# A change to a kernel

A Trainium2 kernel in Tile. Each change is traced through the code before it is run; then its result is given, and at the end why.

## The inputs

From the reference program:

~~~python
D_MODEL = 1024
BATCH = 1
SEQ = 256
DEPTH = 2
GRID_W = 64
CTX_LEN = 256
HEAD_DIM = 64
NA_HEADS = 8
NA_WIDTH = NA_HEADS * HEAD_DIM
NA_WIN_ROWS = 8
NA_WIN_COLS = 16
NA_QBLOCK_COLS = 16
NA_KBLOCK_COLS = 2 * NA_WIN_COLS
LRU_WIDTH = D_MODEL // 2
LRU_BLOCKS = 8
LRU_BLOCK = LRU_WIDTH // LRU_BLOCKS
LRU_CONV_W = 4
LRU_C = 8.0
MIX_WIDTH = NA_WIDTH + LRU_WIDTH
MIX_IN_WIDTH = 3 * NA_WIDTH + 2 * LRU_WIDTH
FNET_GROUPS = 4
N_EXPERTS = 16
N_EXPERT_GROUPS = 4
EXPERTS_PER_GROUP = N_EXPERTS // N_EXPERT_GROUPS
TOP_K = 2
D_FF_EXPERT = 512
N_EVEN_LAYERS = (DEPTH + 1) // 2
N_ODD_LAYERS = DEPTH // 2
RMS_EPS = 1e-6
MASK_VALUE = -1e30
kernel_name = "hybrid_na_rglru_fnet_grouped_moe"
~~~

The reference program's inputs, by name, type and shape:

~~~text
x: float32 [1, 256, 1024]
c: float32 [1, 1024]
ctx: float32 [1, 256, 1024]
c_ctx: float32 [1024]
ada_w: float32 [2, 1024, 6144]
ada_b: float32 [2, 6144]
norm_mix: float32 [2, 1024]
norm_ffn: float32 [2, 1024]
mix_w_in: float32 [1, 1024, 2560]
mix_w_out: float32 [1, 1024, 1024]
na_q_norm: float32 [1, 64]
na_k_norm: float32 [1, 64]
na_rpb: float32 [1, 8, 15, 31]
lru_conv_w: float32 [1, 4, 512]
lru_conv_b: float32 [1, 512]
lru_gate_r_w: float32 [1, 2, 8, 64, 64]
lru_gate_r_b: float32 [1, 2, 512]
lru_gate_i_w: float32 [1, 2, 8, 64, 64]
lru_gate_i_b: float32 [1, 2, 512]
lru_lambda: float32 [1, 2, 512]
fnet_w_out: float32 [1, 1024, 1024]
router_w: float32 [1024, 16]
router_bias: float32 [16]
moe_w_gate: float32 [2, 16, 1024, 512]
moe_w_up: float32 [2, 16, 1024, 512]
moe_w_down: float32 [2, 16, 512, 1024]
~~~

## The kernel

This version passes the check below. Parts that the changes do not touch are left out, as marked.

~~~python
from collections import deque
from contextlib import ExitStack, nullcontext
import concourse.bass as bass
import concourse.tile as tile
from concourse import mybir
from concourse._compat import with_exitstack
F32 = mybir.dt.float32
F32R = mybir.dt.float32r
BF16 = mybir.dt.bfloat16
I32 = mybir.dt.int32
AF = mybir.ActivationFunctionType
ALU = mybir.AluOpType
AX = mybir.AxisListType
D = 1024
T = 256
NH = 8
NE = 16
CAP = 64
EPS = 1e-6
NEG = 1e30
NSLOT = 16
PRI = 50
LOW = 60
ADA = [(0, 4), (0, 5), (0, 6), (0, 7), (0, 8), (0, 9), (1, 0), (1, 2), (1, 1), (1, 3), (1, 6)]
ON_PE = (2, 3, 9)
# ... lines 26 to 28 left out
ORDER = 'aaQBaaGaaaVpoaaaa'
EK = 'vgvgvggv'
EQ = 'vggvggvv'
EG = 'gggggvgv'
EV = 'vgvvggvv'
EO = 'vvvgvggvvgvvgvvg'
EF = 'vvggggvggvvggvgg'
W_K = ('31130222', '00133332', '03020224')
W_Q = ('01113011', '11312604')
W_G = ('32333144', '30245330')
W_V = ('32302246', '10113150')
W_A = ('0004010431', '0120140124')
W_P = '12462755'
HALVES = (0, 512, 1024)
CUTS = (0, 256, 512, 768, 1024)
class Chunk:
    def __init__(self, stream, name, src, by_cols=False):
        self.stream = stream
        self.name = name
        self.by_cols = by_cols
        self.src = [src[i] for i in range(2)]
        self.n = src.shape[2]
    def part(self, i):
        return self.stream.where[self.name, i][1]
    def ready(self, i):
        return (self.name, i) in self.stream.where
    def __getitem__(self, index):
        _, k, *cols = index
        if self.by_cols:
            c, = cols
            i, n = c.start // 512, c.start // 512 * 512
            return self.part(i)[:, k, c.start - n:c.stop - n]
        i, k = divmod(k, self.n)
        return self.part(i)[(slice(None), k, *cols)]
    def done(self, i):
        self.stream.give(self.keep(i))
    def used(self, k):
        if (k + 1) % self.n == 0:
            self.done(k // self.n)
    def keep(self, i):
        return self.stream.where.pop((self.name, i))[0]
class Stream:
    def __init__(self, nc, pool, n):
        self.nc = nc
        self.pool = pool
        self.free = deque(range(n))
        self.items = deque()
        self.where = {}
        self.chunks = {}
    def chunk(self, name, *spec):
        self.chunks[name] = Chunk(self, name, *spec)
        return self.chunks[name]
    def add(self, items):
        for it in items:
            self.items.extend([(it, 0), (it, 1)] if isinstance(it, Chunk) else [it])
    def tile(self, s, name, dt=F32):
        return self.pool.tile([128, 2048], dt, tag=f"slot{s}", name=name)
    def alloc(self, chunk, i):
        s = self.free.popleft()
        self.where[chunk.name, i] = s, self.tile(s, f"slot{s}").rearrange("p (k f) -> p k f", k=chunk.n)
    def pump(self):
        while self.items:
            c, i, *cols = self.items[0]
            if not isinstance(c, Chunk):
                self.nc.sync.dma_start(out=c, in_=i)
            elif c.ready(i) or self.free:
                if not c.ready(i):
                    self.alloc(c, i)
                sl = (slice(None), slice(None), *cols)
                self.nc.sync.dma_start(out=c.part(i)[sl], in_=c.src[i][sl])
            else:
                break
            self.items.popleft()
    def get(self, name):
        return self.chunks[name]
    def take(self):
        return self.free.popleft()
    def give(self, s):
        self.free.append(s)
        self.pump()
# ... lines 109 to 130 left out
):
    nc = tc.nc
    ve, ac, te, gp = nc.vector, nc.scalar, nc.tensor, nc.gpsimd
    ENG = {"v": ve, "g": gp}
    const = ctx.enter_context(tc.tile_pool(name="const", bufs=1))
    slots = ctx.enter_context(tc.tile_pool(name="slots", bufs=1))
    data = ctx.enter_context(tc.tile_pool(name="data", bufs=1))
    tiny = ctx.enter_context(tc.tile_pool(name="tiny", bufs=1))
    ps = ctx.enter_context(tc.tile_pool(name="ps", bufs=4, space=bass.MemoryType.PSUM))
    def acc(name="acc"):
        return ps.tile([128, 512], F32, tag="acc", name=name)
    def wps(name="w"):
        return ps.tile([128, 512], F32, tag="w", name=name, bufs=3)
    def gps(name="g"):
        return ps.tile([128, 512], F32, tag="g", name=name, bufs=1)
    def buf(name, tag, size, bufs):
        return data.tile([128, size], F32, tag=tag, name=name, bufs=bufs)
    def t8k(name):
        return buf(name, "t8k", 2048, 2)
    def t4k(name):
        return buf(name, "t4k", 1024, 4)
    def t2k(name):
        return buf(name, "t2k", 520, 4)
    def t1k(name):
        return buf(name, "t1k", 256, 2)
    def a8(name, shape):
        return data.tile(shape, F32, tag="a8", name=name)
    def b8(name, shape):
        return data.tile(shape, F32, tag="b8", name=name)
    def tn(shape, name, dt=F32, bufs=1):
        return tiny.tile(shape, dt, tag=name, name=name, bufs=bufs)
    st = Stream(nc, slots, NSLOT)
    def ada_item(l, j):
        return st.chunk(("a", l, j), ada_w[l, j])
    def win_item(i):
        return st.chunk(("win", i), w_in[i])
    def exp_items(l):
# ... lines 168 to 171 left out
        for n, p in order:
            pair = [st.chunk((n, l, e), {"g": moe_g, "u": moe_u, "d": moe_d}[n][l, e], n == "d")
                    for e in (2 * p, 2 * p + 1)]
            if (l, n, p) == (1, "d", 7):
                r += [(c, a // 512, slice(a % 512, a % 512 + b - a)) for a, b in zip(CUTS, CUTS[1:]) for c in pair]
            else:
                r += [(c, i) for i in range(2) for c in pair]
        return r
    WQ, WK, WV, WXB, WGB = range(5)
    s_h = [st.take() for _ in range(4)]
    smA = data.tile([94, 128], F32, tag="t1k", name="smA", bufs=2)
    smB = data.tile([96, 128], F32, tag="t1k", name="smB", bufs=2)
    cst = const.tile([128, 352], F32, name="cst")
    rw = const.tile([128, 8, 32], F32, name="rw")
    rb = const.tile([128, NE], F32, name="rb")
# ... lines 187 to 194 left out
    xt = data.tile([128, 2, D], F32, tag="x", name="xt")
# ... lines 196 to 202 left out
    def load_ada(ks):
        c = slice(ks[0] % 4 * 128, ks[-1] % 4 * 128 + 128)
        for j in (ks[0] // 4, 2 + ks[0] // 4):
            for i in range(2):
                nc.sync.dma_start(out=a_s[j].part(i)[:, :, c], in_=a_s[j].src[i][:, :, c])
    def load_wx(k):
        i, k = divmod(k, 4)
        nc.sync.dma_start(out=Wx.part(i)[:, k:k + 2], in_=Wx.src[i][:, k:k + 2])
# ... lines 211 to 222 left out
    cols = const.tile([128, 190], F32, name="cols")
# ... lines 224 to 237 left out
    sc32 = const.tile([128, 8, 32], F32, name="sc32")
    gp.memset(sc32, 0.0)
    ac.activation(sc32[:, :, 0:2], cols[:, 0:16].rearrange("p (k s) -> p k s", s=2), AF.Silu)
    qn8 = const.tile([128, 1], F32, name="qn8")
    ve.tensor_scalar(qn8, qn, 0.125, None, op0=ALU.mult)
    eps = const.tile([128, 1], F32, name="eps")
    ve.memset(eps, EPS)
    junk = const.tile([128, 1], F32, name="junk")
    cnt = const.tile([128, 2, 128], BF16, name="cnt")
    before = t1k("before")[:, 0:128]
# ... lines 248 to 250 left out
    modc = [const.tile([128, 48], F32, name=f"modc{l}") for l in range(2)]
    modx = const.tile([128, 16], F32, name="modx")
    a_col = {}
    def table(f, dep):
        return ac.activation(junk, dep, f, scale=0.0, bias=eps)
    def ada_te(l, parts, with_ctx=False, ps_=gps, after=None, used=None):
# ... lines 257 to 264 left out
        r = t1k("gvr")
        with tc.issue_after(after.ins) if after else nullcontext():
            ac.activation(r[0:m, 0:128], p[0:m, 0:128], AF.Copy)
        te.transpose(p[:, 128:128 + m], r[0:m, 0:128], ident[0:m, 0:m])
        def finish():
            q = 0
            while q < len(parts):
                o, n = parts[q][2], 1
                while q + n < len(parts) and parts[q + n][2] == o + n:
                    n += 1
                for first, dst in ((128, modc[l]), (129, modx))[:2 if with_ctx else 1]:
                    e = first + 32 * (q + n - 1) + 1
                    ve.tensor_tensor(dst[:, o:o + n], p[:, first + 32 * q:e:32], ada_b[l][:, o:o + n], op=ALU.add)
                q += n
        return finish
    def ada_pe(l, j, ps_=gps, after=None):
        W = st.get(("a", l, j))
        return ada_te(l, [(W, q * 128, 4 * j + q) for q in range(4)], ps_=ps_, after=after, used=W.used)
    def ada_step(l, j):
        while not st.get(("a", l, j)).ready(1):
            yield
        finish = ada_pe(l, j)
        yield
        finish()
        yield
    def ada_ve(l, j):
        W = st.get(("a", l, j))
        while not W.ready(0):
            yield
        r = buf("gva", "gva", 512, 1)
        with tc.high_priority(-LOW):
            ve.tensor_scalar(r, W[:, 0], sc32[:, 0, 0:1], None, op0=ALU.mult)
        yield
        for k in range(1, 8):
            while k == 4 and not W.ready(1):
                yield
            with tc.high_priority(-LOW):
                ve.scalar_tensor_tensor(r, W[:, k], sc32[:, k, 0:1], r, op0=ALU.mult, op1=ALU.add)
            W.used(k)
# ... lines 304 to 311 left out
    def split(dst_h, src, dst_l, eng):
        ac.activation(dst_h, src, AF.Copy)
        eng.tensor_tensor(dst_l, src, dst_h.bitcast(F32), op=ALU.subtract)
    def split_w(W, eng=gp):
        t = t4k("wp").bitcast(F32R)
        h, lo = t[:, 0:512], t[:, 512:1024]
        with tc.high_priority(PRI):
            split(h, W, lo, eng)
        return h, lo
    def mm3(p, lhs, rhs, start, stop):
        te.matmul(out=p, lhsT=lhs[0], rhs=rhs[0], start=start, stop=False)
        te.matmul(out=p, lhsT=lhs[0], rhs=rhs[1], start=False, stop=False)
        te.matmul(out=p, lhsT=lhs[1], rhs=rhs[0], start=False, stop=stop)
    def scale_col(name, mod, o, gain, s=slice(0, 8)):
        if name not in a_col:
            a_col[name] = const.tile([128, 8], F32, name=name)
        ve.scalar_tensor_tensor(a_col[name][:, s], mod[:, o + s.start:o + s.stop], 1.0, gain[:, s],
                                op0=ALU.add, op1=ALU.mult)
        return a_col[name]
    def gate_rows(l, o):
        dg = t4k("dg")
        dv = dg.rearrange("p (k c) -> p k c", k=8)
        gp.tensor_tensor(dv, ident[:, None, :].to_broadcast([128, 8, 128]),
                         modc[l][:, o:o + 8, None].to_broadcast([128, 8, 128]), op=ALU.mult)
        g = data.tile([128, D], F32, tag="gate", name="gate")
        for h in range(2):
            p = wps("gb")
            te.matmul(out=p, lhsT=ones, rhs=dg[:, h * 512:(h + 1) * 512], start=True, stop=True)
            ac.activation(g[:, h * 512:(h + 1) * 512], p, AF.Copy)
        return g
    def rms_scale(src, dst, tb):
        ss = tn([128, 1], "ss", bufs=2)
        jk = t2k("jk")[:, 0:512].bitcast(BF16)
        ac.activation(jk, src[:, tb], AF.Square, accum_out=ss)
        rs = tn([128, 1], "rs", bufs=2)
        ac.activation(rs, ss, AF.Sqrt, scale=1.0 / D, bias=eps)
        ve.reciprocal(rs, rs)
        return ve.tensor_scalar(dst[:, tb], src[:, tb], rs, None, op0=ALU.mult)
    class Task:
        def __init__(self, *gens):
            self.gens = deque(gens)
        def __call__(self, n=1):
            while n > 0 and self.gens:
                if next(self.gens[0], self) is self:
                    self.gens.popleft()
                else:
                    n -= 1
            return not self.gens
    neg = tn([128, 8], "sp0")
    ve.tensor_scalar(neg, lam, -1.0, 0.0, op0=ALU.mult, op1=ALU.max)
    z = tn([128, 8], "sp1")
    def softplus_exp():
        ac.activation(z, lam, AF.Abs)
        ac.activation(z, z, AF.Exp, scale=-1.0)
    table(AF.Sqrt, sc32[:, 0, 0:1])
    spm8 = const.tile([128, 8], F32, name="spm8")
    sp4 = const.tile([128, 8], F32, name="sp4c")
# ... lines 369 to 385 left out
    h4 = [st.tile(s, "h", F32R).rearrange("p (k t) -> p k t", k=4) for s in s_h]
# ... lines 387 to 393 left out
    def transposed(k):
        p = wps("tp")
        for i in range(4):
            src = xn if i < 2 else xc
            te.transpose(p[:, i * 128:(i + 1) * 128], src[:, i % 2, k * 128:(k + 1) * 128], ident)
        return p
# ... lines 400 to 412 left out
    def rows(p, w, nt, k):
        for t in range(nt):
            c = slice(t * 128, (t + 1) * 128)
            mm3(p[t], (hH[k][:, c], hL[k][:, c]), w, k == 0, k == 7)
    def channels(p, w, n, k):
        for b in range(4):
            c = slice(b * 128, (b + 1) * 128)
            first, last = (True, True) if n == 512 else (b % 2 == 0, b % 2 == 1)
            mm3(p[b], (w[0][:, c], w[1][:, c]), (hH[k][:, 0:n], hL[k][:, 0:n]), k == 0 and first, k == 7 and last)
    xp = [acc("xb") for _ in range(4)]
    def ada_first(ks):
        ada_te(0, [(a_s[j], k % 4 * 128, 4 * j + k % 4) for j in (ks[0] // 4, 2 + ks[0] // 4) for k in ks], True)()
# ... lines 425 to 440 left out
    bg = [st.tile(s, "bg") for s in s_bg]
# ... lines 442 to 449 left out
    for c in ORDER:
        st.add(named[c] if c in named else [ada_item(*next(ada))])
    st.add([(rw, router_w), (rb, router_b[None, :].to_broadcast([128, NE]))])
    st.add([ada_item(*a) for n in FILL0 for a in n])
# ... lines 454 to 460 left out
    kT, qg = (st.tile(s, "kq") for s in s_kq)
# ... lines 462 to 474 left out
    def convolution():
        for cb in range(4):
            xv = xvs[cb]
            o = xcT[:, cb].rearrange("p (s t) -> p s t", s=2)
            ve.tensor_scalar(o, xv[:, :, 0:256], conv_w[:, cb:cb + 1], conv_b[:, cb:cb + 1], op0=ALU.mult, op1=ALU.add)
            for tap in range(1, 4):
                c = tap * 4 + cb
                ve.scalar_tensor_tensor(o, xv[:, :, tap:tap + 256], conv_w[:, c:c + 1], o, op0=ALU.mult, op1=ALU.add)
            yield
    def gemm(W, step, on):
        w = {k: split_w(W[:, k], ENG[on[k]]) for k in range(2)}
        for k in range(8):
            if k + 2 < 8:
                w[k + 2] = split_w(W[:, k + 2], ENG[on[k + 2]])
                W.used(k + 2)
            step(w.pop(k), k)
            yield
    def evacuate(ps_, dsts):
        with tc.high_priority(PRI):
            for t, (p, dst) in enumerate(zip(ps_, dsts)):
                if t % 2:
                    ve.tensor_copy(dst, p)
                else:
                    ac.activation(dst, p, AF.Copy)
    def head_norm(ps_, dstT, gain):
# ... lines 500 to 519 left out
    yl = data.tile([128, D], F32, tag="gate", name="yl")
    yv = yl.rearrange("p (b t) -> p b t", b=4)
    class Recurrence:
        def __init__(self, d):
            self.d = d
# ... lines 525 to 537 left out
        def scan(self):
            d, R, I = self.d, self.R, self.I
            A = b8("A", [128, 4, 512])
# ... lines 541 to 558 left out
            for cb in range(4):
                h = A[:, cb]
                if d == 0:
                    ve.tensor_tensor_scan(h[:, 256:512], R[:, cb, 256:512], I[:, cb, 256:512], 0.0,
                                          op0=ALU.mult, op1=ALU.add)
                    ve.tensor_tensor_scan(yv[:, cb], R[:, cb, 0:256], I[:, cb, 0:256], h[:, 511:512],
                                          op0=ALU.mult, op1=ALU.add)
                else:
                    ve.tensor_tensor_scan(h[:, ::-1], R[:, cb, ::-1], I[:, cb, ::-1], 0.0, op0=ALU.mult, op1=ALU.add)
                    ve.tensor_tensor(yv[:, cb], yv[:, cb], h[:, 0:256], op=ALU.add)
# ... lines 569 to 573 left out
    scan = [Task(r.scan()) for r in rec]
    side = Task(*[(ada_step if i in ON_PE else ada_ve)(*a) for i, a in enumerate(ADA)])
    for n, _ in enumerate(gemm(st.get(("win", WK)), lambda w, k: rows(kp, w, 4, k), EK)):
        conv(int(W_K[2][n]))
# ... lines 578 to 616 left out
    def cat_rec():
        for b in range(4):
            gp.tensor_tensor(yv[:, b], gT[:, b], yv[:, b], op=ALU.mult)
            split(catH[:, 4 + b], yv[:, b], catL[:, 4 + b], gp)
            yield
    units = [(h, tb) for h in range(NH) for tb in range(2)]
    s_of, P_of, PT_of = {}, {}, {}
    def scores(u):
        h, tb = units[u]
        r = slice(64 * (h % 2), 64 * (h % 2) + 64)
        s_of[u] = s = wps("s")
        te.matmul(out=s, lhsT=qT[r, h // 2, tb * 128:(tb + 1) * 128], rhs=kT[r, h // 2, :], start=True, stop=True)
    def softmax(u):
        h, tb = units[u]
        s = s_of.pop(u)
        sl = s[:, 0:256].rearrange("p (m c) -> p m c", m=4)
        ve.tensor_tensor(sl, sl, bias_t[h // 4][:, h % 4, 2 - 2 * tb:6 - 2 * tb, :], op=ALU.add)
        mx = tn([128, 1], "mx", bufs=4)
        ve.tensor_reduce(mx, s, axis=AX.X, op=ALU.max, negate=True)
        P = t2k("P")[:, 0:512]
        sm = tn([128, 1], "sm", bufs=4)
        ac.activation(P, s, AF.Exp, bias=mx, accum_out=sm)
        P_of[u] = P, sm
    def probs(u):
        P, sm = P_of[u]
        ve.reciprocal(sm, sm)
        ve.tensor_scalar(P, P, sm, None, op0=ALU.mult)
    def probs_t(u):
        h, tb = units[u]
        if tb == 0:
            PT_of[h] = t4k("PT").rearrange("p (c t) -> p c t", c=4)
        P, _ = P_of.pop(u)
        w = wps("pt")
        for c in range(4):
            te.transpose(w[:, c * 128:(c + 1) * 128], P[:, c * 128:(c + 1) * 128], ident)
        ac.activation(PT_of[h][:, :, tb * 128:(tb + 1) * 128], w.rearrange("p (c t) -> p c t", c=4), AF.Copy)
    def weighted(h):
        av = gps("av")
        for c in range(4):
            for i in range(2):
                te.matmul(out=av[64 * i:64 * i + 64, 0:256], lhsT=v[:, c, (h + i) * 64:(h + i + 1) * 64],
                          rhs=PT_of[h + i][:, c], start=(c == 0), stop=(c == 3))
        split(catH[:, h // 2], av[:, 0:256], catL[:, h // 2], ve)
    def attention():
        n = len(units)
        for u in range(n + 4):
# ... lines 663 to 673 left out
            if 0 <= u - 3 < n:
                probs_t(u - 3)
            if u >= 4 and (u - 4) % 4 == 3:
                weighted(units[u - 4][0] - 1)
            yield
    def add_gated(p, gate, tb, c, eng=ve):
        n = c.stop - c.start
        m = t2k("gm")
        ve.tensor_tensor(m[:, 0:n], p, gate[:, c], op=ALU.mult)
        eng.tensor_tensor(xt[:, tb, c], xt[:, tb, c], m[:, 0:n], op=ALU.add)
    def project(srcH, srcL, W, order, on):
        p = [acc("mix") for _ in range(4)]
        steps = [(k, h) for k in order for h in range(2)]
        def piece(i):
            k, h = steps[i]
            r = split_w(W(k // 4)[:, k % 4, h * 512:(h + 1) * 512], ENG[on[i]])
            if h:
                W(k // 4).used(k % 4)
            return r
# ... lines 693 to 709 left out
    for n in range(10):
        if n < 2:
            cat(2)
        else:
            mp = next(mix)
        att(int(W_A[1][n]))
        side(int(W_A[0][n]))
    att(99)
    gate = gate_rows(0, 16)
    for n, _ in enumerate(mix):
        side(int(W_P[n]))
    side(99)
    def normed(p4, gate, into=None):
        xn = t8k("xn").rearrange("p (t c) -> p t c", t=2) if into is None else into
        table(AF.Sqrt, p4[0][:, 0:1])
        for tb in range(2):
            for h in range(2):
                add_gated(p4[tb * 2 + h], gate, tb, slice(h * 512, (h + 1) * 512))
            last = rms_scale(xt, xn, tb)
        return xn, last
    def moe(l, xn, store):
        a2 = scale_col(f"a2_{l}", modc[l], 32, g_ffn[l])
        b2 = modc[l][:, 24:32]
        pre = table(AF.Sigmoid, xn[:, 1, 0:1])
        fins = fill(l, 0, pre)
        h2T = t8k("h2T").rearrange("p (k t) -> p k t", k=8)
        for kk in range(4):
            p = wps("tp")
            for i in range(4):
                k = 2 * kk + i // 2
                at = te.transpose(p[:, i * 128:(i + 1) * 128], xn[:, i % 2, k * 128:(k + 1) * 128], ident)
            for i in range(2):
                k = 2 * kk + i
                pv = p[:, i * 256:(i + 1) * 256]
                if i:
                    ve.tensor_scalar(h2T[:, k], pv, a2[:, k:k + 1], b2[:, k:k + 1], op0=ALU.mult, op1=ALU.add)
                else:
                    ac.activation(h2T[:, k], pv, AF.Identity, scale=a2[:, k:k + 1], bias=b2[:, k:k + 1])
        for f in fins:
            f()
        lg = wps("lg")
        last = ac.activation(junk, h2T[:, 6, 0:1], AF.Sigmoid, scale=0.0, bias=eps)
        for k in range(8):
            q = slice(32 * (k % 4), 32 * (k % 4) + 32)
            at = te.matmul(out=lg[q, 0:T], lhsT=rw[:, k, :], rhs=h2T[:, k, :], start=(k < 4), stop=(k >= 4))
        lr = t1k("lr")
        ve.tensor_copy(lr, lg[:, 0:T])
        lv = lg[:, T:T + 32].rearrange("p (t e) -> p t e", t=2)
        for tb in range(2):
            at = te.matmul(out=lv[:, tb], lhsT=lr[:, tb * 128:(tb + 1) * 128], rhs=pick, start=True, stop=True)
        sc = tn([128, 2, NE], "sc")
        ac.activation(sc, lv, AF.Sigmoid)
        pre = table(AF.Silu, sc[:, 0, 0:1])
        with tc.issue_after(at.ins):
            fins = fill(l, 1, pre)
        xh = b8("xh", [128, 2, D]).bitcast(F32R)
        xl = a8("xl", [128, 2, D]).bitcast(F32R)
        with tc.issue_after(last.ins):
            for tb in range(2):
                ac.activation(xh[:, tb], xn[:, tb], AF.Copy)
        for tb in range(2):
            gp.tensor_tensor(xl[:, tb], xn[:, tb], xh[:, tb].bitcast(F32), op=ALU.subtract)
        sel = tn([128, 2, NE], "sel")
        ve.tensor_tensor(sel, sc, rb[:, None, :].to_broadcast([128, 2, NE]), op=ALU.add)
        def place(val, n, name):
            d = buf("cmp", "gva", 512, 1)[:, 0:128].rearrange("p (n a b) -> p n a b", a=4, b=4)[:, 0:n]
            ve.tensor_tensor(d, val[:, :, None, :].to_broadcast([128, n, 4, 4]),
                             val[:, :, :, None].to_broadcast([128, n, 4, 4]), op=ALU.subtract)
            ve.tensor_tensor(d, d, ties[:, None].to_broadcast([128, n, 4, 4]), op=ALU.is_gt)
            r = tn([128, n, 4], name)
            ve.reduce_sum(r.rearrange("p n c -> p (n c)"), d.rearrange("p n c i -> p (n c) i"), axis=AX.X)
            return r
        sv = sel.rearrange("p t (g e) -> p (t g) e", e=4)
        pe = place(sv, 8, "pe")
        top = tn([128, 8, 4], "top")
        ve.scalar_tensor_tensor(top, pe, 2.0, sv, op0=ALU.is_lt, op1=ALU.mult)
        gs = tn([128, 2, 4], "gs")
        ve.reduce_sum(gs.rearrange("p t g -> p (t g)"), top, axis=AX.X)
        pg = place(gs, 2, "pg")
        ing = tn([128, 8], "ing")
        ve.tensor_scalar(ing, pg.rearrange("p t g -> p (t g)"), 0.0, None, op0=ALU.is_equal)
        oh = tn([128, 2, NE], "oh", BF16)
        ve.scalar_tensor_tensor(oh.rearrange("p t (g e) -> p (t g) e", e=4), pe, 2.0,
                                ing[:, :, None].to_broadcast([128, 8, 4]), op0=ALU.is_lt, op1=ALU.mult)
        rk = wps("rk")
        te.matmul(out=rk[:, 0:32], lhsT=cnt[:, 0], rhs=oh.rearrange("p t e -> p (t e)"), start=True, stop=False)
        te.matmul(out=rk[:, 16:32], lhsT=cnt[:, 1], rhs=oh[:, 0], start=False, stop=True)
        te.matmul(out=rk[:, 32:48], lhsT=cnt[:, 1], rhs=oh[:, 0], start=True, stop=False)
        te.matmul(out=rk[:, 32:48], lhsT=cnt[:, 1], rhs=oh[:, 1], start=False, stop=True)
        gates = tn([128, 2, NE], "gates")
        ve.tensor_tensor(gates, sc, oh, op=ALU.mult)
        sg = tn([128, 2], "sg")
        ve.reduce_sum(sg, gates, axis=AX.X)
        ve.reciprocal(sg, sg)
        ve.tensor_tensor(gates, gates, sg[:, :, None].to_broadcast([128, 2, NE]), op=ALU.mult)
        rank = tn([128, 2, NE], "rank")
        ve.scalar_tensor_tensor(rank, rk[:, 0:32].rearrange("p (t e) -> p t e", t=2), 1.0, oh, op0=ALU.add, op1=ALU.mult)
        cm = tn([128, 1], "cm")
        ve.reduce_max(cm, rk[:, 32:48], axis=AX.X)
        ci = tn([128, 1], "ci", I32)
        ve.tensor_copy(ci, cm)
        over = tn([128, 2, NE], "over")
        at = ve.scalar_tensor_tensor(over, rank, float(CAP), gates, op0=ALU.is_gt, op1=ALU.mult)
        with tc.issue_after(at.ins):
            for f in fins:
                f()
        sg_of = {}
        def gather(b):
            e = 4 * b
            S = t2k("S")[:, 0:512].bitcast(F32R)
            s4 = S.rearrange("p (t e c) -> p t e c", t=2, e=4)
            ve.tensor_tensor(s4, iota1[:, None, None, :].to_broadcast([128, 2, 4, 64]),
                             rank[:, :, e:e + 4, None].to_broadcast([128, 2, 4, 64]), op=ALU.is_equal)
            xg = t8k("xg").rearrange("p (k c) -> p k c", k=8)
            for kk in range(4):
                if kk == 2:
                    yield xg
                p = wps("xg")
                for i in range(2):
                    k = 2 * kk + i
                    n = 0
                    for xx in (xh, xl):
                        for tb in range(2):
                            at_xg[0] = te.matmul(out=p[:, i * 256:(i + 1) * 256], lhsT=xx[:, tb, k * 128:(k + 1) * 128],
                                                 rhs=S[:, tb * 256:(tb + 1) * 256], start=(n == 0), stop=(n == 3))
                            n += 1
                for i in range(2):
                    k = 2 * kk + i
                    pv = p[:, i * 256:(i + 1) * 256]
                    if i:
                        ve.tensor_scalar(xg[:, k], pv, a2[:, k:k + 1], b2[:, k:k + 1], op0=ALU.mult, op1=ALU.add)
                    else:
                        ac.activation(xg[:, k], pv, AF.Identity, scale=a2[:, k:k + 1], bias=b2[:, k:k + 1])
            SG = buf("SG", "gva", 512, 1)
            gp.tensor_tensor(SG.rearrange("p (t e c) -> p t e c", t=2, e=4), s4.bitcast(F32),
                             gates[:, :, e:e + 4, None].to_broadcast([128, 2, 4, 64]), op=ALU.mult)
            sg_of[b] = SG
            yield xg
        def half(i):
            return slice(64 * i, 64 * i + 64)
        yacc = [acc("ya") for _ in range(4)]
        at_xg = [None]
        xg = [*gather(0)][-1]
        with tc.issue_after(at_xg[0].ins):
            fins = fill(l, 2)
        pend = None
        def scatter(p, yH, yL, ST, tbs=(0, 1)):
            for tb in tbs:
                for h in range(2):
                    for n, y in enumerate((yH, yL)):
                        te.matmul(out=yacc[tb * 2 + h], lhsT=ST[:, tb * 128:(tb + 1) * 128], rhs=y[:, h * 512:(h + 1) * 512],
                                  start=(p == 0 and n == 0), stop=(n == 1 and p == (6 if store else 7)))
        def finish(c, yH, yL, ST):
            n = c.stop - c.start
            w = wps("z")
            z = [w[:, tb * n:tb * n + n] for tb in range(2)]
            for tb in range(2):
                for i, y in enumerate((yH, yL)):
                    te.matmul(out=z[tb], lhsT=ST[:, tb * 128:(tb + 1) * 128], rhs=y[:, c], start=(i == 0), stop=(i == 1))
            for tb in range(2):
                add_gated(z[tb], gate, tb, c)
                nc.sync.dma_start(out=out[tb * 128:(tb + 1) * 128, c], in_=xt[:, tb, c])
        def up(p, xg):
            i0 = 2 * (p % 2)
            gu = [wps("g"), wps("u")]
            for n, q in zip("gu", gu):
                W = [st.get((n, l, 2 * p + i)) for i in range(2)]
                for k in range(8):
                    for i in range(2):
                        te.matmul(out=q[half(i), :], lhsT=xg[:, k, half(i0 + i)], rhs=W[i][:, k],
                                  start=(k == 0), stop=(k == 7))
                    for i in range(2):
                        W[i].used(k)
            act = t2k("act")[:, 0:512]
            ac.activation(act, gu[0], AF.Silu)
            ve.tensor_tensor(act, act, gu[1], op=ALU.mult)
            w = gps("st")
            for tb in range(2):
                te.transpose(w[:, tb * 128:(tb + 1) * 128], sg_of[p // 2][:, tb * 256 + i0 * 64:tb * 256 + i0 * 64 + 128], ident)
            gcol = tn([128, 1], "gcol", bufs=2)
            ve.reduce_sum(gcol, w[:, 0:256], axis=AX.X)
            ST = t1k("ST").bitcast(F32R)
            ve.tensor_scalar(ST, w[:, 0:256], 0.0, None, op0=ALU.is_gt)
            return p, act, gcol, ST
        def transposed_act(act):
            w = gps("at")
            for q in range(4):
                te.transpose(w[:, q * 128:(q + 1) * 128], act[:, q * 128:(q + 1) * 128], ident)
            aT = t2k("aT")[:, 0:512]
            ve.tensor_copy(aT, w)
            return aT
        def down(p, aT, gcol, ST):
            last = store and p == 7
            if last:
                for i in range(4):
                    add_gated(yacc[i], gate, i // 2, slice(i % 2 * 512, i % 2 * 512 + 512), gp)
            yH = t4k("yH").bitcast(F32R)
            yL = t4k("yL").bitcast(F32R)
            W = [st.get(("d", l, 2 * p + i)) for i in range(2)]
            cuts = CUTS if last else HALVES
            for c in map(slice, cuts, cuts[1:]):
                dn = wps("dn")[:, 0:c.stop - c.start]
                for fc in range(4):
                    for i in range(2):
                        te.matmul(out=dn[half(i), :], lhsT=aT[:, fc * 128 + 64 * i:fc * 128 + 64 * i + 64],
                                  rhs=W[i][:, fc, c], start=(fc == 0), stop=(fc == 3))
                ac.activation(yH[:, c], dn, AF.Copy, scale=gcol)
                ve.scalar_tensor_tensor(yL[:, c], dn, gcol, yH[:, c].bitcast(F32), op0=ALU.mult, op1=ALU.subtract)
                if last:
                    finish(c, yH, yL, ST)
                if c.stop % 512 == 0:
                    for i in range(2):
                        W[i].done(c.start // 512)
            return p, yH, yL, ST
        early = None
        for p in range(8):
            if p == 2:
                scatter(*pend)
                pend = None
                gate = gate_rows(l, 40)
                overflow(l, ci, over, xh, xl, a2, b2, gate)
            u = early or up(p, xg)
            if p == 0:
                for f in fins:
                    f()
            if pend:
                scatter(*pend, (0,))
            if p < 6 and p % 2 == 0:
                nxt = gather(p // 2 + 1)
            if p < 6 and not pend:
                xg_ = next(nxt)
            if store and p == 6:
                early = up(7, xg)
            act_t = transposed_act(u[1])
            if pend:
                scatter(*pend, (1,))
                if p < 6:
                    xg_ = next(nxt)
            if p == 5 and l == 0:
                load_dft()
            pend = down(u[0], act_t, *u[2:])
            if p % 2 == 1 and p < 7:
                xg = xg_
        if not store:
            scatter(*pend)
        return yacc, gate
    def overflow(l, ci, over, xh, xl, a2, b2, gate):
        n = nc.values_load(ci[0:1, 0:1], min_val=0, max_val=T)
        with tc.If(n > CAP):
            h2T = t8k("oh").rearrange("p (k t) -> p k t", k=8)
            for tb in range(2):
                for q in range(2):
                    xs = t2k("ox")[:, 0:512]
                    c = slice(q * 512, (q + 1) * 512)
                    ve.tensor_tensor(xs, xh[:, tb, c].bitcast(F32), xl[:, tb, c].bitcast(F32), op=ALU.add)
                    p = wps("ot")
                    for i in range(4):
                        te.transpose(p[:, i * 128:(i + 1) * 128], xs[:, i * 128:(i + 1) * 128], ident)
                    for i in range(4):
                        k = q * 4 + i
                        ve.tensor_scalar(h2T[:, k, tb * 128:(tb + 1) * 128], p[:, i * 128:(i + 1) * 128],
                                         a2[:, k:k + 1], b2[:, k:k + 1], op0=ALU.mult, op1=ALU.add)
            for e in range(NE):
                for f in range(4):
                    fs = slice(f * 128, (f + 1) * 128)
                    p = wps("og")
                    for j, src in enumerate((moe_g, moe_u)):
                        W = t4k("ow").rearrange("p (k f) -> p k f", k=8)
                        for i in range(2):
                            nc.gpsimd.dma_start(out=W[:, 4 * i:4 * i + 4], in_=src[l, e, i, :, :, fs])
                        for k in range(8):
                            te.matmul(out=p[:, j * 256:(j + 1) * 256], lhsT=W[:, k], rhs=h2T[:, k], start=(k == 0), stop=(k == 7))
                    a = t1k("oa")
                    ac.activation(a, p[:, 0:256], AF.Silu)
                    ve.tensor_tensor(a, a, p[:, 256:512], op=ALU.mult)
                    for h in range(2):
                        c = slice(h * 512, (h + 1) * 512)
                        Wd = t2k("owd")[:, 0:512]
                        nc.gpsimd.dma_start(out=Wd, in_=moe_d[l, e, h, :, f])
                        for tb in range(2):
                            y = wps("oy")
                            te.matmul(out=y, lhsT=a[:, tb * 128:(tb + 1) * 128], rhs=Wd, start=True, stop=True)
                            m = t2k("om")[:, 0:512]
                            ve.scalar_tensor_tensor(m, y, over[:, tb, e:e + 1], gate[:, c], op0=ALU.mult, op1=ALU.mult)
                            ve.tensor_tensor(xt[:, tb, c], xt[:, tb, c], m, op=ALU.add)
    def fill(l, n, after=None):
        return [ada_pe(*a, ps_=(gps, wps)[i], after=after) for i, a in enumerate((FILL0, FILL1)[l][n])]
    def load_dft():
        dts.append(t2k("dft")[:, 0:514].rearrange("p (t c) -> p t c", t=2))
        st.items.appendleft((dts[0], dft))
        st.pump()
    dts = []
    xn, _ = normed(mp, gate)
    yacc, gate = moe(0, xn, False)
    xn, last = normed(yacc, gate, a8("xn", [128, 2, D]))
    dt = dts[0]
    a1 = scale_col("a1_1", modc[1], 8, g_mix[1])
    b16 = const.tile([128, 8], F32, name="b16")
    ve.tensor_scalar(b16, modc[1][:, 0:8], 16.0, None, op0=ALU.mult)
    side = Task(*[ada_ve(*a) for a in A1_LATE if a[1] < 10])
    Y = t8k("Y").rearrange("p (k c) -> p k c", k=8)
    for cb in range(8):
        with tc.issue_after(last.ins):
            side()
        p = wps("f1")
        for tb in range(2):
            te.matmul(out=p[:, 0:257], lhsT=xn[:, tb, cb * 128:(cb + 1) * 128], rhs=dt[:, tb], start=(tb == 0), stop=(tb == 1))
        y = Y[:, cb]
        ve.tensor_scalar(y[:, 0:129], p[:, 0:129], a1[:, cb:cb + 1], None, op0=ALU.mult)
        ve.tensor_tensor(y[:, 0:1], y[:, 0:1], b16[:, cb:cb + 1], op=ALU.add)
        ac.activation(y[:, 129:256], p[:, 130:257], AF.Copy, scale=a1[:, cb:cb + 1])
    fH = b8("fH", [128, 8, T]).bitcast(F32R)
    fL = a8("fL", [128, 8, T]).bitcast(F32R)
    for gp2 in range(2):
        Yg = Y[:, 4 * gp2:4 * gp2 + 4].rearrange("p (g b) c -> p g b c", g=2)
        pc, pn, pq = acc("pc"), acc("pn"), acc("pq")
        c3 = pc[:, 0:258].rearrange("p (g t) -> p g t", g=2)
        n3 = pn[:, 0:258].rearrange("p (g t) -> p g t", g=2)
        q3 = pq[:, 0:254].rearrange("p (g t) -> p g t", g=2)
        for b in range(2):
            k = dict(start=(b == 0), stop=(b == 1))
            te.matmul(out=q3, lhsT=dt[:, b, 129:257], rhs=Yg[:, :, b, 129:256], **k)
            te.matmul(out=c3, lhsT=dt[:, b, 0:128], rhs=Yg[:, :, b, 0:129], **k)
            te.matmul(out=n3[0:32], lhsT=dt[:, b, 128:160], rhs=Yg[:, :, b, 0:129], **k)
        qs = t2k("qs")[:, 0:254].rearrange("p (g t) -> p g t", g=2)
        ac.activation(qs, q3, AF.Copy)
        fm = [t2k("fm")[:, 0:512].rearrange("p (g t) -> p g t", g=2) for _ in range(2)]
        for i, (first, second) in enumerate(((ALU.subtract, ALU.add), (ALU.add, ALU.subtract))):
            f = fm[i]
            ac.activation(f[:, :, 0:129:128], c3[:, :, 0:129:128], AF.Copy)
            ve.tensor_tensor(f[:, :, 1:128], c3[:, :, 1:128], qs, op=first)
            ve.tensor_tensor(f[:, :, 255:128:-1], c3[:, :, 1:128], qs, op=second)
            if i:
                ac.activation(f[0:1, :, 0:129], n3[0:1], AF.Copy)
                ac.activation(f[0:1, :, 255:128:-1], n3[0:1, :, 1:128], AF.Copy)
            fh, fl = (z.rearrange("p (g m) t -> p g m t", m=2)[:, 2 * gp2:2 * gp2 + 2, i] for z in (fH, fL))
            split(fh, f, fl, ve)
        side(3)
    gate = gate_rows(1, 16)
    for mp in project(fH, fL, lambda h: st.get(("fw", h)), range(8), EF):
        side(2)
    side(99)
    xn, _ = normed(mp, gate)
    moe(1, xn, True)
def lay_out(x, c, ctx, c_ctx, ada_w, ada_b, norm_mix, norm_ffn, mix_w_in, mix_w_out, na_q_norm, na_k_norm, na_rpb,
            lru_conv_w, lru_conv_b, lru_gate_r_w, lru_gate_r_b, lru_gate_i_w, lru_gate_i_b, lru_lambda,
            fnet_w_out, router_w, router_bias, moe_w_gate, moe_w_up, moe_w_down):
    import numpy as np
    f = np.float32
    r = {}
    r["x_in"] = np.asarray(x)[0]
    r["ctx_in"] = np.asarray(ctx)[0]
    r["ada_w"] = np.asarray(ada_w).reshape(2, 2, 4, 128, 12, 512).transpose(0, 4, 1, 3, 2, 5)
    r["w_in"] = np.asarray(mix_w_in)[0].reshape(2, 4, 128, 5, 512).transpose(3, 0, 2, 1, 4)
    r["w_out"] = np.asarray(mix_w_out)[0].reshape(2, 2, 2, 128, D).transpose(0, 1, 3, 2, 4)
    order = np.concatenate([np.arange(129), np.arange(255, 128, -1)])
    r["fnet_w"] = np.asarray(fnet_w_out)[0].reshape(4, 256, D)[:, order]
    r["fnet_w"] = r["fnet_w"].reshape(2, 2, 2, 128, D).transpose(0, 1, 3, 2, 4)
    r["moe_g"] = np.asarray(moe_w_gate).reshape(2, NE, 2, 4, 128, 512).transpose(0, 1, 2, 4, 3, 5)
    r["moe_u"] = np.asarray(moe_w_up).reshape(2, NE, 2, 4, 128, 512).transpose(0, 1, 2, 4, 3, 5)
    r["moe_d"] = np.asarray(moe_w_down).reshape(2, NE, 4, 128, 2, 512).transpose(0, 1, 4, 3, 2, 5)
    cc = np.stack([np.asarray(c)[0].reshape(8, 128), np.asarray(c_ctx).reshape(8, 128)], axis=1).reshape(16, 128)
    rows = [cc, np.asarray(norm_mix).reshape(16, 128), np.asarray(norm_ffn).reshape(16, 128),
            np.asarray(lru_conv_b)[0].reshape(4, 128), np.asarray(lru_conv_w)[0].reshape(16, 128),
            np.asarray(lru_gate_r_b)[0].reshape(8, 128), np.asarray(lru_gate_i_b)[0].reshape(8, 128),
            np.asarray(lru_lambda)[0].reshape(8, 128),
            np.tile(np.asarray(na_q_norm)[0], 2)[None], np.tile(np.asarray(na_k_norm)[0], 2)[None],
            np.asarray(ada_b).reshape(96, 128)]
    r["small"] = np.concatenate(rows, axis=0)
    gw = np.stack([np.asarray(lru_gate_r_w)[0], np.asarray(lru_gate_i_w)[0]])
    gw = gw.reshape(2, 2, 4, 2, 64, 64).transpose(3, 4, 0, 1, 2, 5).reshape(128, 2, 2, 4, 64)
    r["gate_w"] = gw
    r["router_w"] = np.pad(np.asarray(router_w).reshape(8, 128, 16).transpose(1, 0, 2), ((0, 0), (0, 0), (0, 16)))
    r["router_b"] = np.asarray(router_bias)
    rpb = np.asarray(na_rpb)[0]
    qc = np.arange(64)
    kc = np.arange(64)
    dc = np.clip(kc[None] - qc[:, None], -15, 15) + 15
    cs = np.clip(qc - 8, 0, 48)[:, None]
    valid = (kc[None] >= cs) & (kc[None] < cs + 16)
    nb = np.full((2, 64, NH, 6, 64), -NEG, f)
    for par in range(2):
        for m in range(6):
            t = rpb[:, m - 2 - par + 7][:, dc].transpose(1, 0, 2)
            nb[par, :, :, m] = np.where(valid[:, None, :], t, f(-NEG))
    r["na_bias"] = nb.reshape(128, NH, 6, 64)
    p = np.arange(128)
    i4 = np.arange(4)
    cst = np.zeros((128, 352), f)
    cst[:, 0:128] = np.eye(128)
    cst[:, 128:256] = 1.0
    cst[:, 256:320] = np.arange(1, 65)
    cst[:, 320:336] = np.where(i4[None] < i4[:, None], f(-1.2e-38), f(0)).reshape(16)
    cst[:, 336:352] = p[:, None] % 32 == np.arange(16)[None]
    r["tri"] = (p[:, None] < p[None]).astype(f)
    r["consts"] = cst
    n = np.arange(256)
    ang = 2.0 * np.pi * ((n[:, None] * n[None]) % 256) / 256.0
    m = np.concatenate([np.cos(ang)[:, :129], np.sin(ang)[:, :128]], axis=1) / 16.0
    r["dft"] = m.astype(f).reshape(2, 128, 257).transpose(1, 0, 2)
    return {k: np.ascontiguousarray(a) for k, a in r.items()}
def kernel(**inputs):
    import numpy as _np
    import concourse.bacc as _bacc
    import concourse.tile as _tile
    from concourse import mybir as _mybir
    from concourse.bass_utils import run_bass_kernel_spmd as _run
    nc = _bacc.Bacc("TRN2", target_bir_lowering=False, num_devices=1)
    arrays = {f"in_{n}_dram": a for n, a in lay_out(**inputs).items()}
    args = {n[3:-5]: nc.dram_tensor(n, a.shape, _mybir.dt.from_np(a.dtype), kind="ExternalInput").ap() for n, a in arrays.items()}
    o = nc.dram_tensor("out_0_dram", (T, D), F32, kind="ExternalOutput").ap()
    with _tile.TileContext(nc) as tc:
        hybrid_layers(tc, out=o, **args)
    r = _run(nc, [arrays], core_ids=[0])
    return _np.asarray(r.results[0]["out_0_dram"]).reshape(1, T, D)
~~~

## The check

Each version is built for the chip and then run in the instruction-level simulator with its race detector on. The run must end, and the outputs must be finite and agree with the reference within bounds. A version can fail by a data race, a semaphore race, a deadlock, NaN or inf, wrong values, a read of memory that it has not written, or a refusal by the build. The simulator fills memory that was never written with NaN and refuses most reads of bytes that still belong to an earlier tile. Tile gives a tile its slot at its first write; tiles of one tag take their slots in the order in which the code first writes them, while other ready work may be reordered; a deadlock over slots is found when the kernel is built. The race detector takes semaphore waits and drains, with what follows from them, as order. Queue order serves between TensorE's matmuls and transposes, except in the row-tile case below; on another engine it does not order a compute instruction's write after an earlier compute instruction's read, whatever the distance. It also counts as data races, when nothing orders them, two engines on one PSUM bank and 32-partition quadrant, reads included; two matmuls from different row tiles of one tiling mode into one bank and quadrant; and two Pool instructions in which different Q7 cores both read or both write the same 16 partitions, the cores being counted from each operand's start partition. A wait on an engine's compute instruction covers its earlier compute instructions. Most reads of SBUF or PSUM bytes last written under another tensor's name are refused, padding included.

## Change 1, to the kernel above

~~~diff
--- before.py
+++ after.py
@@ -922,36 +922,38 @@
                         W[i].done(c.start // 512)
             return p, yH, yL, ST
         early = None
-        for p in range(8):
-            if p == 2:
+        with tc.manual_schedule(engines={mybir.EngineType.PE}):
+            for p in range(8):
+                if p == 2:
+                    scatter(*pend)
+                    pend = None
+                    gate = gate_rows(l, 40)
+                    overflow(l, ci, over, xh, xl, a2, b2, gate)
+                u = early or up(p, xg)
+                if p == 0:
+                    for f in fins:
+                        f()
+                ahead = store and p == 6
+                if pend:
+                    scatter(*pend, (0, 1) if ahead else (0,))
+                if p < 6 and p % 2 == 0:
+                    nxt = gather(p // 2 + 1)
+                if p < 6 and not pend:
+                    xg_ = next(nxt)
+                if ahead:
+                    early = up(7, xg)
+                act_t = transposed_act(u[1])
+                if pend and not ahead:
+                    scatter(*pend, (1,))
+                    if p < 6:
+                        xg_ = next(nxt)
+                if p == 5 and l == 0:
+                    load_dft()
+                pend = down(u[0], act_t, *u[2:])
+                if p % 2 == 1 and p < 7:
+                    xg = xg_
+            if not store:
                 scatter(*pend)
-                pend = None
-                gate = gate_rows(l, 40)
-                overflow(l, ci, over, xh, xl, a2, b2, gate)
-            u = early or up(p, xg)
-            if p == 0:
-                for f in fins:
-                    f()
-            if pend:
-                scatter(*pend, (0,))
-            if p < 6 and p % 2 == 0:
-                nxt = gather(p // 2 + 1)
-            if p < 6 and not pend:
-                xg_ = next(nxt)
-            if store and p == 6:
-                early = up(7, xg)
-            act_t = transposed_act(u[1])
-            if pend:
-                scatter(*pend, (1,))
-                if p < 6:
-                    xg_ = next(nxt)
-            if p == 5 and l == 0:
-                load_dft()
-            pend = down(u[0], act_t, *u[2:])
-            if p % 2 == 1 and p < 7:
-                xg = xg_
-        if not store:
-            scatter(*pend)
         return yacc, gate
     def overflow(l, ci, over, xh, xl, a2, b2, gate):
         n = nc.values_load(ci[0:1, 0:1], min_val=0, max_val=T)
~~~

### Trace

1. The diff in order.
 - Hunk part a wraps `for p in range(8)` and the closing `if not store: scatter(*pend)` in `with tc.manual_schedule(engines={mybir.EngineType.PE})`. By its name and argument this fixes the TensorE order to the code's order. No buffer is named.
 - Part b adds `ahead = store and p == 6`. When it is true, `scatter(*pend, (0, 1))` runs before `early = up(7, xg)`, touching `yacc` (tag acc), `yH`/`yL` (t4k) and `ST` (t1k).
 - Part c makes the later `scatter(*pend, (1,))` and `next(nxt)` conditional on `not ahead`.
 - No shape, tag, `bufs` or new tile changes.

2. Control flow, run by hand.
 - p=0: `pend` is None, so `nxt = gather(1)` and the first half run. p=1: `scatter(...,(0,))`, then `(1,)`, then the second half; `xg = xg_`.
 - p=2: a full scatter, `pend = None`, gate, overflow; gather(2) first half. p=3: second half.
 - p=4: `pend` is set, so gather(3) runs its first half after the (1,) scatter. p=5: second half.
 - p=6, store: `ahead` is true; both halves of pend 5 are scattered, up(7) runs, and the second block is skipped. It held a `next` only under `p < 6`, so nothing is lost.
 - p=7: `ahead` is false, `u = early`, and pend 6 is scattered in two parts, with `stop` true at p==6. Each (p, tb) up to p=6 is scattered exactly once. With store false the path is as before, and the final scatter of p=7 keeps its stop.

3. Accumulation in `yacc`. Each of the four tiles has its own bank. `start=(p == 0 and n == 0)` comes once per bank and 512 columns are covered. Moving (1,) of pair 5 earlier leaves it after pair 4 and before pair 6 in the same bank. The PSUM page of the Trainium skill says a matmul without `first_mm` adds where the bit is set; no other group opens in these banks, so the sum is intact.

4. Does a fixed TensorE order close a cycle over slots? A cycle can come from a tile whose first write waits for the release of a tile that a later TensorE instruction still reads. Start with t1k, `bufs=2`. At p=6 with the old split, ST5 would still await its tb=1 scatter, ST6 belongs to `u`, and up(7) writes ST7: three tiles on two slots. With TensorE fixed, up(7)'s DVE write of ST7 would wait for the scatter of tb=1. That scatter would follow `transposed_act`, behind up(7)'s transposes, but those precede the ST7 write and do not need it.

5. Correction to step 4: the transposes for ST7 do not wait for ST7, so even the old split would reach the scatter, although tightly. In the new code the question vanishes: `(0, 1) if ahead` finishes ST5 first, leaving ST6 and ST7 on two slots. On other trips ST(p) is written in `up(p)` while only ST(p-1) is pending: two.

6. Tag g, one slot. `st` is written by transposes and read by `reduce_sum` and `tensor_scalar` inside `up`; `at` is written next and read by `tensor_copy`. At p=6 the order is st6, st7, at6, each read in place. At p=0, `fill(l, 2)` may hold the g slot until `f()`, traced after up(0). Does st0 hang on it? The remaining reader is `ve.tensor_tensor(dst..., p[...], ada_b...)`, a DVE instruction. DVE is not in `engines`, and its inputs come from the earlier fill transposes, so it can be issued first. What `ada_te` does before that is left out.

7. Tag w, three slots. `up` holds g and u; a fill tile at p=0 could be a third, released by the same free DVE instruction. Within `gather` each `p` is drained before the next is needed. `down` holds dn plus z in `finish`. Overflow holds og and oy. The peak is at most three.

8. t2k, four slots.
 - p=1: S1, act1, aT1. p=5: S3, act5, aT5, then dft for l=0, after the second half of gather(3) has finished S3.
 - p=6, store: act6, act7, aT6.
 - p=7: aT7 and transient `gm`. None exceeds four.

9. t4k, four slots: yH and yL of pair p are written in `down(p)` after pair p-1 has been scattered, and `dg` and `ow` come at p=2 with `pend` cleared. The peak stays within four. t8k, two slots: xg0 and xg1 at p=0 to 1; at p=2 xg1 and `oh`; then xg2 after `oh` is finished.

10. gva, one slot: SG(b+1) is written at the end of `gather`, at p=1, 3 and 5, after `up(p)` transposed the old one. SG3 serves up(6) and up(7). gcol has two buffers: gcol6 and gcol7, gcol5 having been read in down(5).

11. The weight stream. `used` and `done` run at trace time, and the order of `up` and `down` calls is unchanged: up(7) still precedes down(6). So `st.get` and `part` see the same readiness, and the DMAs are emitted in the same order. Each refill waits for TensorE reads traced before it, which a fixed order issues earlier.

12. Row tiles and PSUM conflicts. The matmuls into `q[half(i), :]` and `dn[half(i), :]` use lhsT on all 128 partitions, so they share one row tile; their outputs start at partition 0 or 64, so the two halves differ in column tile and land in different quadrants. No row-tile pair arises in the block. The dependencies that Tile draws between TensorE and the ACT/DVE readers are untouched; the diff removes no wait, only a free ordering.

13. `overflow` places a `tc.If` and `values_load` inside the manual block. Its TensorE instructions come between scatter(1) and up(2) in code order, and the language already treats an `If` as one unit. gate_rows' `gb` precede it. Nothing printed conflicts, yet how the builder treats a nested `If` here is not shown; the verdict does not rest on that.

14. Weighing: no new bytes, operands or tiles; every scatter happens once; live tiles per tag fit in code order. The riskiest access is up(7)'s ST7 write on two t1k slots, closed by `scatter(*pend, (0, 1) if ahead else (0,))`. The forecast is a pass, with a residual risk of a build deadlock.

Verdict before the run: it passes the check (chance of passing: 82 in 100).

### Result

The version passed the check. It also gave the right result on a Trainium2 chip.

## Why change 1 passed

A near version deadlocked:

~~~text
DeadlockException: Deadlock detected!
Tile at_11533 (needed by I-11534, InstMatmult from kernel.py::897) is waiting for a slot of tag 'g' of pool 'ps' (bufs=1); all of that tag's slots are held by st_11526.
Tile ST_11531 (needed by I-11532, InstTensorScalarPtr from kernel.py::892) is waiting for a slot of tag 't1k' of pool 'data' (bufs=2); all of that tag's slots are held by ST_11348, ST_11483.
If the tiles on a line above must be live at the same time, raise bufs= for their tag or give some of them another tag.
  line 1122, in kernel: with _tile.TileContext(nc) as tc:
~~~

From that version to this one:

~~~diff
--- before.py
+++ after.py
@@ -934,14 +934,15 @@
                     for f in fins:
                         f()
+                ahead = store and p == 6
                 if pend:
-                    scatter(*pend, (0,))
+                    scatter(*pend, (0, 1) if ahead else (0,))
                 if p < 6 and p % 2 == 0:
                     nxt = gather(p // 2 + 1)
                 if p < 6 and not pend:
                     xg_ = next(nxt)
-                if store and p == 6:
+                if ahead:
                     early = up(7, xg)
                 act_t = transposed_act(u[1])
-                if pend:
+                if pend and not ahead:
                     scatter(*pend, (1,))
                     if p < 6:
~~~

The weakest point is trip p=6 with `store` true, where `up(7, xg)` runs early. Tag t1k has two slots, held by ST of pairs 5 and 6, so pair 7's ST can be written only once every scatter reading pair 5's ST is done. `scatter(*pend, (0, 1) if ahead else (0,))` issues both halves before `early = up(7, xg)`, so no reader of that ST comes later.

The near version scattered only half 0 there and left `scatter(*pend, (1,))` after `transposed_act`. Its message gives two waits: at_11533 needs the single g slot held by st_11526, and ST_11531 needs a t1k slot while ST_11348 and ST_11483 hold both. The code closes the ring: st_11526 is freed only after `ve.tensor_scalar(ST, ...)` reads it, and the fixed TensorE order puts the half-1 scatter, the last reader of pair 5's ST (likely ST_11348), behind the transposes into `at`.

The kernel before the change had the same split, but without `manual_schedule` that scatter, being ready, could be moved ahead of the blocked transposes. The rule comes from the message and the stated slot behaviour.

The trace in hindsight. The forecast was right. Step 14 decided it by naming the ST7 write and its line, but steps 4 and 5 lost the reason.

Step 5 is false: "even the old split would reach the scatter, although tightly". It never does: the transposes into `at` come before it, and they need the g slot that st7 holds until ST7 is written. Step 4's "do not need it" covers only up(7)'s own transposes. Step 6 lists "st7, at6, each read in place", yet with the old split st7's second read cannot run.

Step 5's "two" on other trips is one at p=0 and p=2, where nothing is pending.

Step 6's question about g at p=0 rests partly on left-out lines; the pass settles it for the build, as it does step 13's nested `If`.

To carry over. When a change fixes one engine's order over a loop that runs a stage early, follow each waiting tile to the last reader of the slot it needs, through every tag in between, and check that this reader is not issued behind the waiting instruction on the fixed engine.
